# A change to a kernel

A Trainium2 kernel in Tile. Each change is traced through the code before it is run; then its result is given, and at the end why.

## The inputs

From the reference program:

~~~python
D_MODEL = 1024
BATCH = 1
SEQ = 2048
DEPTH = 1
ATTN_HEADS = 8
ATTN_KV_HEADS = 2
HEAD_DIM = 64
ATTN_GROUP = ATTN_HEADS // ATTN_KV_HEADS
ATTN_WIDTH = ATTN_HEADS * HEAD_DIM
KV_WIDTH = ATTN_KV_HEADS * HEAD_DIM
ROT_DIM = HEAD_DIM // 4
ROPE_THETA = 500000.0
IDX_HEADS = 4
IDX_DIM = 64
TOPK_MAX = 256
Q_BLOCK = 128
SSM_HEADS = 16
SSM_HEAD_DIM = 64
SSM_WIDTH = SSM_HEADS * SSM_HEAD_DIM
SSM_GROUPS = 4
SSM_HEADS_PER_GROUP = SSM_HEADS // SSM_GROUPS
SSM_STATE = 64
CONV_K = 4
CHUNK = 128
CONV_WIDTH = SSM_WIDTH + 2 * SSM_GROUPS * SSM_STATE
N_BRANCH = 2
EPS = 1e-6
SPLIT_SIZES = (ATTN_WIDTH, KV_WIDTH, KV_WIDTH, ATTN_WIDTH,
               IDX_HEADS * IDX_DIM, IDX_DIM, IDX_HEADS,
               SSM_WIDTH, SSM_WIDTH, SSM_GROUPS * SSM_STATE, SSM_GROUPS * SSM_STATE, SSM_HEADS,
               N_BRANCH * D_MODEL)
IN_WIDTH = sum(SPLIT_SIZES)
SPLIT_OFFSETS = tuple(int(o) for o in np.cumsum(SPLIT_SIZES)[:-1])
_drawn_inputs = setup_inputs
def setup_inputs(seed: int = 0) -> dict:
    key = jax.random.key(seed)
    ks = jax.random.split(key, 16)
    f32 = jnp.float32
    x = jax.random.normal(ks[0], (BATCH, SEQ, D_MODEL), f32)
    offset = jax.random.randint(ks[1], (BATCH, 1), 0, 4096, dtype=jnp.int32)
    positions = jnp.arange(SEQ, dtype=jnp.int32)[None, :] + offset
    norm_w = 1.0 + 0.02 * jax.random.normal(ks[2], (DEPTH, D_MODEL), f32)
    w_in = jax.random.normal(ks[3], (DEPTH, D_MODEL, IN_WIDTH), f32) * D_MODEL ** -0.5
    gate_bias = 0.01 * jax.random.normal(ks[4], (DEPTH, N_BRANCH * D_MODEL), f32)
    conv_w = jax.random.normal(ks[5], (DEPTH, CONV_K, CONV_WIDTH), f32) * CONV_K ** -0.5
    conv_b = 0.01 * jax.random.normal(ks[6], (DEPTH, CONV_WIDTH), f32)
    u = jax.random.uniform(ks[7], (DEPTH, SSM_HEADS), f32)
    dt0 = jnp.exp(u * (jnp.log(0.1) - jnp.log(0.001)) + jnp.log(0.001))
    dt_bias = dt0 + jnp.log(-jnp.expm1(-dt0))
    a_log = jnp.log(jax.random.uniform(ks[8], (DEPTH, SSM_HEADS), f32, 1.0, 16.0))
    d_skip = 1.0 + 0.1 * jax.random.normal(ks[9], (DEPTH, SSM_HEADS), f32)
    ssm_norm_w = 1.0 + 0.02 * jax.random.normal(ks[10], (DEPTH, SSM_WIDTH), f32)
    w_branch_a = jax.random.normal(ks[11], (DEPTH, ATTN_WIDTH, D_MODEL), f32) * ATTN_WIDTH ** -0.5
    w_branch_b = jax.random.normal(ks[12], (DEPTH, SSM_WIDTH, D_MODEL), f32) * SSM_WIDTH ** -0.5
    w_out = jax.random.normal(ks[13], (DEPTH, D_MODEL, D_MODEL), f32) * D_MODEL ** -0.5
    final_norm_w = 1.0 + 0.02 * jax.random.normal(ks[14], (D_MODEL,), f32)
    return {"x": x, "positions": positions, "norm_w": norm_w, "w_in": w_in, "gate_bias": gate_bias,
            "conv_w": conv_w, "conv_b": conv_b, "dt_bias": dt_bias, "a_log": a_log, "d_skip": d_skip,
            "ssm_norm_w": ssm_norm_w, "w_branch_a": w_branch_a, "w_branch_b": w_branch_b,
            "w_out": w_out, "final_norm_w": final_norm_w}
def setup_inputs(seed=0):
    import zlib
    import numpy as np
    out = dict(_drawn_inputs(seed))
    spreads = {}
    factors = {'norm_w': 3.604,
     'gate_bias': 27.472,
     'conv_b': 26.036,
     'ssm_norm_w': 94.564,
     'final_norm_w': 23.659,
     'd_skip': 27.241}
    for name, (base, spread) in spreads.items():
        noise = np.random.default_rng([zlib.crc32(name.encode()), seed]).standard_normal(out[name].shape)
        drawn = base * np.exp(spread * noise) if base else spread * noise
        out[name] = __import__('jax').numpy.asarray(drawn.astype(out[name].dtype))
    for name, factor in factors.items():
        out[name] = (out[name] * factor).astype(out[name].dtype)
    return out
~~~

## The kernel

This version passes the check below. Parts that the changes do not touch are left out, as marked.

~~~python
import math
from contextlib import ExitStack
import numpy as _np
import concourse.bass as bass
import concourse.tile as tile
from concourse import mybir
from concourse.masks import make_identity
FT = mybir.dt.float32
F16 = mybir.dt.float16
BF = mybir.dt.bfloat16
I32 = mybir.dt.int32
U8 = mybir.dt.uint8
# ... lines 13 to 16 left out
PSUM = bass.MemoryType.PSUM
DRAM = bass.MemoryType.DRAM
P = 128
S = 2048
D = 1024
NT = S // P
KC = D // P
H = 8
G = 2
HD = 64
IH = 4
NH = 16
SG = 4
TOPK = 256
EPS = 1e-6
C_Q, C_K, C_V, C_ZA, C_QI = 0, 512, 640, 768, 1280
# ... lines 33 to 38 stand in the diff
    for g in gens:
        yield from g
def _nothing():
    pass
def _run_all(gen):
    while True:
        try:
            next(gen)
        except StopIteration as e:
            return e.value
def _take(gen, n):
    for _ in range(n):
        try:
            yield next(gen)
        except StopIteration:
            return
def _pace(gen, t):
    while t > 0:
        try:
            w = next(gen)
        except StopIteration:
# ... lines 60 to 64 left out
def _zip(a, b, na, nb):
    ia = ib = 0
    la = lb = True
    while la or lb:
        if la and (not lb or ia * nb <= ib * na):
            try:
                w = next(a)
                ia += 1
                yield w
            except StopIteration:
                la = False
        elif lb:
            try:
                w = next(b)
                ib += 1
                yield w
            except StopIteration:
                lb = False
def interleave(main, sides):
    total = max(1e-9, main[1])
    done, pos = 0.0, [0.0] * len(sides)
    for w in main[0]:
        done += w
        for k, (gen, ln) in enumerate(sides):
            while pos[k] is not None and pos[k] < ln * done / total:
                try:
                    pos[k] += next(gen)
                except StopIteration:
                    pos[k] = None
    for k, (gen, ln) in enumerate(sides):
        if pos[k] is not None:
            for _ in gen:
                pass
T_MIN = 16.0
# ... lines 99 to 107 stand in the diff
    def pool(name, bufs, **kw):
        return ctx.enter_context(tc.tile_pool(name=name, bufs=bufs, **kw))
    x_d = a["x"][0]
    w_d = a["w_in"][0]
    cst = pool("cst", 1)
    dram = pool("dram", 1, space=DRAM)
    sm = pool("sm", 4)
    xctx = ExitStack()
    xp = xctx.enter_context(tc.tile_pool(name="xp", bufs=1))
    xsctx = ExitStack()
    xs = xsctx.enter_context(tc.tile_pool(name="xs", bufs=1))
    psc = ExitStack()
    psA = psc.enter_context(tc.tile_pool(name="psA", bufs=3, space=PSUM))
    psT = psc.enter_context(tc.tile_pool(name="psT", bufs=3, space=PSUM))
    psL = psc.enter_context(tc.tile_pool(name="psL", bufs=2, space=PSUM))
    def accps(shape, dt=FT):
# ... lines 124 to 157 left out
    wsc = cst.tile([P, 2 * 32], I32, name="wsc")
    wns = cst.tile([P, 32, KC], FT, name="wns")
    def pow2(f2, name):
        t = sm.tile([P, 1], I32, name=name + "t", tag="p2t")
# ... lines 162 to 164 left out
        V.tensor_scalar(t, f2.bitcast(I32), 23, None, OP.logical_shift_right)
# ... lines 166 to 172 left out
    def rsqrt(v, n, name, pool_):
# ... lines 174 to 176 left out
        yi = y.bitcast(I32)
        V.tensor_scalar(h, v, -0.5, None, OP.mult)
        V.tensor_scalar(yi, v.bitcast(I32), 1, None, OP.logical_shift_right)
        V.tensor_scalar(yi, yi, -1.0, float(0x5F3759DF), OP.mult, OP.add)
        for _ in range(3):
# ... lines 182 to 185 left out
    def weights_g(src, n, kc, fold, mxf, name, stage, wp, wtag, junk=None):
        st = stage.tile([P, kc, n], FT, name=name + "w", tag="st")
        o = 0
        for sr in (src if isinstance(src, list) else [src]):
            SP.dma_start(st[:, :, o:o + sr.shape[1]], sr.rearrange("(c p) n -> p c n", p=P))
# ... lines 191 to 196 left out
        A.activation(lo if junk is None else junk, st, AF.Square, accum_out=ac)
# ... lines 198 to 206 left out
        if fold is not None:
            ns = wns[:, len(used) - 1, :kc]
            V.tensor_scalar(ns, fold, s, None, OP.mult)
            sc = [ns[:, c:c + 1] for c in range(kc)]
        else:
            sc = [s] * kc
        for c in range(kc):
            PL.tensor_scalar(hi[:, c], st[:, c], sc[c], 0.0, OP.mult, OP.add)
            V.scalar_tensor_tensor(lo[:, c], st[:, c], sc[c], hi[:, c], OP.mult, OP.subtract)
            yield 0.45
        return hi, lo, s, inv
    def weights(*args):
        return _run_all(weights_g(*args))
    MARK("rope")
    cs = xp.tile([P, NT, 16], FT, name="cs")
    sn = xp.tile([P, NT, 16], FT, name="sn")
    with tc.tile_pool(name="pr", bufs=1) as pr:
        posi = pr.tile([P, NT], I32, name="posi")
        SP.dma_start(posi, a["positions"][0].rearrange("(i p) -> p i", p=P))
        posf = pr.tile([P, NT], FT, name="posf")
        V.tensor_copy(posf, posi)
        inv_freq = _np.float32(500000.0) ** (-_np.arange(0, 16, 2, dtype=_np.float32) / _np.float32(16))
        ang = pr.tile([P, NT, 8], FT, name="ang")
        for j in range(8):
            V.tensor_scalar(ang[:, :, j], posf, float(inv_freq[j]), None, OP.mult)
        kk = pr.tile([P, NT, 8], FT, name="kk")
# ... lines 233 to 235 left out
        for _ in range(4):
# ... lines 237 to 244 left out
        ab = pr.tile([P, NT, 8], FT, name="ab")
        V.scalar_tensor_tensor(ab, ang, -1.0, ang, OP.mult, OP.max)
        V.tensor_scalar(ab, ab, -1.0, math.pi / 2, OP.mult, OP.add)
        A.activation(cs[:, :, 0:8], ab, AF.Sin)
        V.tensor_copy(cs[:, :, 8:16], cs[:, :, 0:8])
    xh = xp.tile([P, KC, S], F16, name="xh")
    xl = xp.tile([P, KC, S], F16, name="xl")
    def xbatch(ts, p0):
        MARK("xT")
        n = len(ts)
        ss = p0.tile([P, n], FT, name="ssb")
        th = [p0.tile([P, D], F16, name="th") for _ in ts]
        for k in range(n):
            A.activation(th[k], xts[k], AF.Square, accum_out=ss[:, k:k + 1])
        V.tensor_scalar(ss, ss, 2.0 ** -20 / D, EPS * 2.0 ** -20, OP.mult, OP.add)
        rs = rsqrt(ss, n, "xb", p0)
        tl = [p0.tile([P, D], F16, name="tl") for _ in ts]
        for k, i in enumerate(ts):
# ... lines 263 to 272 left out
    def xtile(i, p0):
# ... lines 274 to 281 left out
        A.activation(th, xt, AF.Square, accum_out=ss)
# ... lines 283 to 298 left out
    def proj(ps, i, hi, lo, first=True, last=True):
        tk = slice(i * P, (i + 1) * P)
# ... lines 301 to 304 left out
    def rope(t, nh, i, pool_, k=1):
        r1 = pool_.tile([P, k, nh, 16], FT, name="r1", tag=f"r1_{nh}", bufs=1)
        r2 = pool_.tile([P, k, nh, 16], FT, name="r2", tag=f"r2_{nh}", bufs=1)
        c_, s_ = cs[:, i:i + k, None, :], sn[:, i:i + k, None, :]
# ... lines 309 to 321 left out
    dts = xs.tile([P, NT, NH], FT, name="dts")
    acm = xs.tile([P, NT, NH], FT, name="acm")
    fst = xs.tile([P, NT, NH], FT, name="fst")
    dec = xs.tile([P, NT, NH // 2], FT, name="dec")
    acr = dram.tile([NT * NH, P], FT, name="acr")
    ecr = dram.tile([NT * NH, P], FT, name="ecr")
    W = {}
    def dt_steps(b, pd):
        MARK("dt")
        while "dt" not in W:
# ... lines 332 to 334 left out
        bs = slice(4 * b, 4 * b + 4)
# ... lines 336 to 405 left out
    def projT(ps, b, hi, lo, m):
        tk = slice(b * 512, (b + 1) * 512)
        ms = slice(m * P, (m + 1) * P)
# ... lines 409 to 416 left out
    def load_bc(pr2, ws):
        MARK("ssdW")
        w = yield from weights_g([w_d[:, C_BB + 128 * pr2:C_BB + 128 * pr2 + 128], w_d[:, C_CB + 128 * pr2:C_CB + 128 * pr2 + 128]],
                                 256, KC, nw, mxn, f"bc{pr2}", ws, wpB, "w0")
        W["bc", pr2] = w[0], w[1], conv_scale(w[3], 8 + pr2, 2, 2, f"cwb{pr2}")
    def load_x(g, ws):
        MARK("ssdW")
        w = yield from weights_g(w_d[:, C_XB + 256 * g:C_XB + 256 * g + 256], 256, KC, nw, mxn, f"x{g}", ws, wpB, f"w{1 + 2 * (g % 2)}")
        W["x", g] = w[0], w[1], conv_scale(w[3], 2 * g, 2, 1, f"cwx{g}")
    def load_z(g, ws):
        MARK("ssdW")
        w = yield from weights_g(w_d[:, C_ZB + 256 * g:C_ZB + 256 * g + 256], 256, KC, nw, mxn, f"z{g}", ws, wpB, f"w{2 + 2 * (g % 2)}")
# ... lines 429 to 433 left out
    def load_i(c0, n, key, tag, ws):
        MARK("ssdW")
        hi, lo, _, _ = yield from weights_g(w_d[:, c0:c0 + n], n, KC, nw, mxn, key, ws, wpB, tag)
        W[key] = hi, lo
    def load_dt(ws, wp):
        MARK("dt")
        hi, lo, _, inv = yield from weights_g(w_d[:, C_DT:C_DT + NH], NH, KC, nw, mxn, "dt", ws, wp, "wd")
# ... lines 441 to 506 left out
    def scan(u):
# ... lines 508 to 511 left out
        st = Sbd[gl]
        if b == 0:
            V.memset(st, 0.0)
        ssq = sp.tile([P, 4], FT, name="ssq")
        hs = slice(4 * g, 4 * g + 4)
        gp = slice(gl * HD, (gl + 1) * HD)
        D_ = {}
        def stage_a(k):
            MARK("ssd")
            c = 4 * b + k
            tk = slice(k * P, (k + 1) * P)
# ... lines 523 to 527 left out
            PE.matmul(pcb, bt[gp, tk], dd[gp, gl, tk], start=True, stop=True)
# ... lines 529 to 543 left out
        def stage_c(k):
# ... lines 545 to 551 left out
            for j in range(2):
                PE.matmul(py[:, j], e0[:, j], st[:, j], start=False, stop=(j == 1))
            if c < NT - 1:
# ... lines 555 to 557 left out
                for j in range(2):
                    for hf in range(2):
                        r = slice(hf * 64, (hf + 1) * 64)
                        V.scalar_tensor_tensor(st[r, j, r], st[r, j, r], dec[r, c, 2 * g + j:2 * g + j + 1], pst[r, j, r], OP.mult, OP.add)
# ... lines 562 to 565 left out
            A.activation(sj, zu[:, k], AF.Square, accum_out=ssq[:, k:k + 1])
# ... lines 567 to 589 left out
        next(tl_, None)
        stage_a(0)
        yield 1
        for k in range(4):
            if k < 2:
                for _ in range(2):
                    if next(tl_, None) is not None:
                        yield 0.5
            else:
                next(tl_, None)
# ... lines 600 to 609 left out
    def need(key):
        while key not in W:
            next(wst[0], None)
    NI = IH * HD + HD + IH
    ictx = ExitStack()
    wpB = ictx.enter_context(tc.tile_pool(name="wpB", bufs=1))
    if True:
        with tc.tile_pool(name="p0", bufs=4) as p0, tc.tile_pool(name="wsS", bufs=2) as wsS:
            gb, gx = load_bc(0, wsS), load_x(0, wsS)
            next(gb)
# ... lines 620 to 623 left out
            next(gx)
            next(gb)
            xbatch(range(4), p0)
            _run_all(gb)
            _run_all(gx)
        ra_ = dict(reuse_waits="tile")
        with tc.tile_pool(name="cp", bufs=2, **ra_) as cp, tc.tile_pool(name="bcp", bufs=2, **ra_) as bcp, \
                tc.tile_pool(name="xzp", bufs=2, **ra_) as xzp, tc.tile_pool(name="sp", bufs=2, **ra_) as sp:
            ectx = ExitStack()
            wsB = ectx.enter_context(tc.tile_pool(name="wsB", bufs=1, **ra_))
            p0b = ectx.enter_context(tc.tile_pool(name="p0b", bufs=1, **ra_))
            pd = ectx.enter_context(tc.tile_pool(name="pd", bufs=1, **ra_))
            xt_ = lambda *ts: _chain(*(xtile(i, p0b) for i in ts))
            wst = [_chain(load_z(0, wsB), load_x(1, wsB), load_z(1, wsB))]
            def x_stream():
                yield from xt_(4, 5)
                yield from dt_steps(0, pd)
                for b in range(1, 4):
                    yield from xt_(*range(max(6, 4 * b), 4 * b + 4))
                    X.add(b)
                    yield from dt_steps(b, pd)
            xst = x_stream()
            for u in range(-1, 15):
# ... lines 647 to 650 left out
                else:
                    while ("dt", u // 2 % 4) not in W:
                        next(xst, None)
                    sides.append((scan(u), 11))
                while (u + 1) // 2 % 4 not in X:
                    next(xst, None)
                if u == 5:
                    wst[0] = _chain(load_bc(1, wsB), load_x(2, wsB), load_z(2, wsB), load_x(3, wsB), load_z(3, wsB))
                    next(wst[0], None)
# ... lines 660 to 663 left out
                if u == 14:
                    wst[0] = _chain(load_i(C_QI, 256, "iq", "w0", wsB), load_i(C_QI + 256, NI - 256, "ik", "w1", wsB))
                    sides.append((_pace(wst[0], tm), tm))
                    gz = projs(15)
                    interleave((_take(gz, 2), 10.2), sides)
                    need("ik")
                    interleave((gz, 10.4), [(scan(15), SC15)])
                else:
                    interleave((projs(u + 1), tm), sides)
            _run_all(TAIL.pop(0))
            ectx.close()
    psc.close()
    psA = psc.enter_context(tc.tile_pool(name="psA1", bufs=4, space=PSUM, reuse_waits="tile"))
    psT = psc.enter_context(tc.tile_pool(name="psT1", bufs=2, space=PSUM, reuse_waits="tile"))
    psL = psc.enter_context(tc.tile_pool(name="psL1", bufs=2, space=PSUM, reuse_waits="tile"))
    MARK("idx")
    kv = pool("kv", 1, side="right", reuse_waits="tile")
# ... lines 681 to 688 left out
    kctx = ExitStack()
    kx = kctx.enter_context(tc.tile_pool(name="kx", bufs=1, side="right", reuse_waits="tile"))
    p1 = ictx.enter_context(tc.tile_pool(name="p1", bufs=2, reuse_waits="tile"))
    kih = kx.tile([P, S], F16, name="kih")
    kil = kx.tile([P, S], F16, name="kil")
    wix = kx.tile([P, NT, IH], FT, name="wix")
    qix = dram.tile([NT, P, IH * P], F16, name="qix")
    if True:
        late = _nothing
        for i in range(NT):
# ... lines 699 to 712 left out
            def late(i=i, hl=hl):
# ... lines 714 to 716 left out
                qt = p1.tile([P, IH, P], F16, name="qt")
                A.copy(qt, pp[:, 0:4])
                V.tensor_copy(kih[:, i * P:(i + 1) * P], pp[:, 4])
                V.tensor_copy(kil[:, i * P:(i + 1) * P], pp[:, 5])
                SP.dma_start(qix[i], qt.rearrange("p h t -> p (h t)"))
        late()
    kihd, kild = dram.tile([P, S], F16, name="kihd"), dram.tile([P, S], F16, name="kild")
    wixd = dram.tile([P, NT, IH], FT, name="wixd")
# ... lines 725 to 729 left out
    xr_ = xctx.enter_context(tc.tile_pool(name="xr_", bufs=1, reuse_waits="tile"))
    ev = xctx.enter_context(tc.tile_pool(name="ev", bufs=2, reuse_waits="tile"))
    wpA = xctx.enter_context(tc.tile_pool(name="wpA", bufs=2, reuse_waits="tile"))
    wsA = xctx.enter_context(tc.tile_pool(name="wsA", bufs=1, reuse_waits="tile"))
    MARK("topk")
# ... lines 735 to 737 left out
    msk = dram.tile([NT, P, S], BF, name="msk")
    tie = junkp.tile([P, S], FT, name="tie")
    PL.iota(tie, pattern=[[1, S]], base=1, channel_multiplier=0, allow_small_or_imprecise_dtypes=True)
    V.tensor_scalar(tie, tie, -TINY, None, OP.mult)
    cbias = cst.tile([P, P], FT, name="cbias")
    V.memset(cbias, 0.0)
    PL.affine_select(cbias, cbias, pattern=[[-1, P]], compare_op=OP.is_ge, fill=-BIG, base=0, channel_multiplier=1)
    cmask = cst.tile([P, P], BF, name="cmask")
    V.memset(cmask, 0.0)
    PL.affine_select(cmask, cmask, pattern=[[-1, P]], compare_op=OP.is_ge, fill=-(2.0 ** 60), base=0, channel_multiplier=1)
    ysc = junkp.tile([P, S], FT, name="ysc")
    kz = cst.tile([P, 4, NT], FT, name="kz")
    SP.dma_start(kz, a["rank"])
    cneg = cst.tile([P, 1], FT, name="cneg")
    V.memset(cneg, -(2.0 ** 60))
    nsel = cst.tile([P, NT], FT, name="nsel")
# ... lines 754 to 769 stand in the diff
                ps = lgps([P, 512])
                PE.matmul(ps[:, :c1 - c0], qt[:, h], kih[:, c0:c1], start=True, stop=False)
                PE.matmul(ps[:, :c1 - c0], qt[:, h], kil[:, c0:c1], start=False, stop=True)
                r = lp.tile([P, 512], FT, name="r", tag="r")
                A.activation(r[:, :c1 - c0], ps[:, :c1 - c0], AF.Relu)
                V.scalar_tensor_tensor(sc[:, c0:c1], r[:, :c1 - c0], wix[:, i, h:h + 1],
                                       tie[:, c0:c1] if h == 0 else sc[:, c0:c1], OP.mult, OP.add,
                                       accum_out=s1[:, c0 // 512:c0 // 512 + 1] if h == IH - 1 else None)
                yield 0.6
    def causal(i, sc):
# ... lines 780 to 786 stand in the diff
        sct = {}
# ... lines 788 to 816 stand in the diff
        V.tensor_tensor(std, mean, mean, OP.mult)
        V.tensor_tensor(s2, s2, rn, OP.mult)
        V.tensor_tensor(s2, s2, std, OP.subtract)
        V.tensor_scalar(s2, s2, 1e-30, None, OP.max)
# ... lines 821 to 827 stand in the diff
        V.tensor_tensor(SS[:, 2], kz[:, 1, ts], cs[:, 0], OP.mult)
        V.tensor_scalar(SS[:, 3:4], cs, -252.5, None, OP.mult)
        V.tensor_copy(SS[:, 5:6], SS[:, 3:4])
        V.tensor_tensor(zz[:, 0], std[:, 0], kz[:, 0, ts], OP.mult)
        V.tensor_tensor(zz, zz, mean, OP.add)
        lo, hi, fl, fh = (SS[:, k:k + 1] for k in range(4))
        thr = XX[:, 0:1]
        def bc_(t, k):
            return t.to_broadcast([P, k, ng])
# ... lines 837 to 844 stand in the diff
                V.reciprocal(t1, t1)
                V.tensor_tensor(t2, t2, fl, OP.mult)
                V.tensor_tensor(t1, t1, t2, OP.mult)
                V.tensor_tensor(XX[:, 0:2], bc_(t1, 2), bc_(lo, 2), OP.add)
            else:
                if ps_ == "M":
                    V.tensor_tensor(t1, lo, zz, OP.max)
                else:
                    V.tensor_scalar(t1, lo, TINY if ps_ == "P" else -2049 * TINY, None, OP.max)
# ... lines 854 to 869 stand in the diff
            V.copy_predicated(SS, MM, XX)
            MMp = None if ps_ == "N" else MM
        V.reciprocal(cs, cs)
        cand = lp.tile([P, ng, 9], FT, name="cand", tag="cand")
        V.tensor_copy(cand[:, :, 0], hi[:, 0])
        for k, i in enumerate(tiles):
# ... lines 876 to 882 stand in the diff
        oh = lp.tile([P, ng, 9], FT, name="oh", tag="oh")
        V.tensor_tensor(oh, kz[:, 2, None, 0:9].to_broadcast([P, ng, 9]), t1[:, 0, :, None].to_broadcast([P, ng, 9]), OP.is_equal)
        V.tensor_reduce(t2[:, 0], oh, axis=AX.X, op=OP.add)
        V.tensor_tensor(oh, oh, cand, OP.mult)
        V.tensor_reduce(t1[:, 0], oh, axis=AX.X, op=OP.add)
        V.tensor_scalar(t2, t2, 1e38, -1e38, OP.mult, OP.add)
        V.tensor_tensor(t1, t1, t2, OP.add)
        for k, i in enumerate(tiles):
# ... lines 891 to 906 stand in the diff
    gd = dram.tile([NT, P, 2 * D], FT, name="gd")
    KHt = [kv.tile([P, S], F16, name=f"KH{g}") for g in range(G)]
    K2t = [kv.tile([P, S], F16, name=f"K2{g}") for g in range(G)]
    Vt = kv.tile([P, NT, G, 130], F16, name="Vt")
    V.memset(Vt, 1.0)
    jkS = xr_.tile([P, KC, 256], I8, name="jkS")
    def sect(c0, n, name):
        return weights_g(w_d[:, c0:c0 + n], n, KC, nw, mxn, name, wsA, wpA, "w", jkS)
    class gates:
        def __init__(self, k):
            self.k = k
        def prep(self):
            k = self.k
            self.hi, self.lo, _, inv_g = yield from sect(C_GT + 256 * k, 256, f"gt{k}")
            self.gi = cst.tile([P, 1], FT, name=f"gi{k}")
            V.tensor_scalar(self.gi, inv_g, 2.0 ** -10, None, OP.mult)
            self.gb = ev.tile([P, 256], FT, name="gb", bufs=1)
            SP.dma_start(self.gb, a["gate_bias"][:, 256 * k:256 * k + 256].to_broadcast([P, 256]))
        def tile(self, i, ps):
            k = self.k
            t = ev.tile([P, 2, 256], FT, name="gt", bufs=3)
            V.scalar_tensor_tensor(t, ps, self.gi, self.gb[:, None, :].to_broadcast([P, 2, 256]), OP.mult, OP.add)
            A.activation(t, t, AF.Tanh, scale=0.5)
            SP.dma_start(gd[i:i + 2, :, 256 * k:256 * k + 256].rearrange("i p n -> p i n"), t)
    class silu_a:
        def __init__(self, k):
            self.k = k
        def prep(self):
            k = self.k
            self.hi, self.lo, _, inv = yield from sect(C_ZA + 256 * k, 256, f"za{k}")
            self.z = cst.tile([P, 1], FT, name=f"zi{k}")
            V.tensor_scalar(self.z, inv, 2.0 ** -11, None, OP.mult)
        def tile(self, i, ps):
            k = self.k
            t = ev.tile([P, 2, 256], FT, name="zt2", tag="gt", bufs=3)
            A.activation(t, ps, AF.Tanh, scale=self.z)
            V.scalar_tensor_tensor(t, t, 1.0, ps, OP.add, OP.mult)
            SP.dma_start(zd[i:i + 2, :, 256 * k:256 * k + 256].rearrange("i p n -> p i n"), t)
    class keys:
        def prep(self):
            self.hi, self.lo, _, self.inv = yield from sect(C_K, 256, "kv")
# ... lines 948 to 951 left out
        def tile(self, i, ps):
            t = ev.tile([P, 2, 4, HD], FT, name="kvt", tag="gt", bufs=3)
            A.activation(t, ps.rearrange("p i (h d) -> p i h d", d=HD), AF.Copy, scale=2.0 ** -15)
            rope(t[:, :, 0:2], 2, i, ev, 2)
            ks = self.kst[0]
            for hf in range(2):
                V.tensor_copy(ks[:, :, :, 0, hf * 64:hf * 64 + 64], t[:, :, 0:2])
            V.tensor_tensor(ks[:, :, :, 1, 0:64], t[:, :, 0:2], ks[:, :, :, 0, 0:64], OP.subtract)
            V.tensor_copy(Vt[:, i:i + 2, :, 0:64], t[:, :, 2:4])
            V.tensor_tensor(Vt[:, i:i + 2, :, 65:129], t[:, :, 2:4], Vt[:, i:i + 2, :, 0:64], OP.subtract)
            def late():
                pp = trps([P, G, 2, 2, P], F16)
                for g in range(G):
                    for j in range(2):
                        for k in range(2):
                            PE.transpose(pp[:, g, j, k], ks[:, k, g, j], id16)
                    V.tensor_copy(KHt[g][:, i * P:(i + 2) * P].rearrange("p (k t) -> p k t", k=2), pp[:, g, 0])
                    A.copy(K2t[g][:, i * P:(i + 2) * P].rearrange("p (k t) -> p k t", k=2), pp[:, g, 1])
            return late
    class queries:
        def __init__(self, k):
            self.k = k
        def prep(self):
            k = self.k
            self.hi, self.lo, _, inv_q = yield from sect(C_Q + 256 * k, 256, f"q{k}")
# ... lines 977 to 979 left out
        def tile(self, i, ps):
            k = self.k
            t = ev.tile([P, 2, 4, HD], FT, name="qt2", tag="gt", bufs=3)
            A.activation(t, ps.rearrange("p i (h d) -> p i h d", d=HD), AF.Copy, scale=2.0 ** -15)
            rope(t, 4, i, ev, 2)
            SP.dma_start(qd[i:i + 2, :, 256 * k:256 * k + 256].rearrange("i p n -> p i n"), t.rearrange("p i h d -> p i (h d)"))
    def project(secs):
        preps = [sec.prep() for sec in secs]
        for _ in preps[0]:
            pass
        late = _nothing
        for k, sec in enumerate(secs):
            nxt = preps[k + 1] if k + 1 < len(secs) else iter(())
            if k == 0:
                next(nxt)
                next(nxt)
            for i in range(0, NT, 2):
                MARK("sect")
                ps = accps([P, 2, 256])
                for h in range(2):
# ... lines 1000 to 1003 left out
                    if i + h < 10:
                        next(nxt, None)
                    if i + h in (9, 13) and k + 2 < len(secs):
                        next(preps[k + 2])
                    yield 2.6
        late()
    qsc = []
    kvs = keys()
    zas = [silu_a(k) for k in range(2)]
    secs = [gates(k) for k in range(8)] + zas + [kvs] + [queries(k) for k in range(2)]
    ptk = project(secs)
    interleave((_take(ptk, NTK), NTK * 2.6), [(topk_stream(), TK)])
    def prep(src, kc, fold_, mxf, name, dst, n0, wsF, od=None):
        acs = sm.tile([P, 2], FT, name=name + "a", tag="wac2")
        sts = []
        for q_ in range(2):
            st = wsF.tile([P, kc, 256], FT, name=f"{name}{q_}w", tag="st")
            SP.dma_start(st, src[:, n0 + 256 * q_:n0 + 256 * q_ + 256].rearrange("(c p) n -> p c n", p=P))
            sts.append(st)
        yield 1
        for q_ in range(2):
# ... lines 1025 to 1030 stand in the diff
            V.tensor_tensor(ac, ac, mxf, OP.mult)
        pf = trps([P, 1])
        PE.matmul(pf, ones, ac, start=True, stop=True)
        f2 = sm.tile([P, 1], FT, name=name + "f", tag="wf2")
        V.tensor_copy(f2, pf)
        s, inv = pow2(f2, name)
        if fold_ is not None:
            ns = wns[:, len(used) - 1, :kc]
            V.tensor_scalar(ns, fold_, s, None, OP.mult)
            sc = [ns[:, c:c + 1] for c in range(kc)]
        else:
            sc = [s] * kc
        for q_ in range(2):
            cs_ = slice(n0 + 256 * q_, n0 + 256 * q_ + 256)
            d = dst
            if od is not None:
                d = [wsF.tile([P, kc, 256], F16, name=f"wod{k}", bufs=1) for k in range(2)]
                cs_ = slice(0, 256)
            for c in range(kc):
                PL.tensor_scalar(d[0][:, c, cs_], sts[q_][:, c], sc[c], 0.0, OP.mult, OP.add)
                V.scalar_tensor_tensor(d[1][:, c, cs_], sts[q_][:, c], sc[c], d[0][:, c, cs_], OP.mult, OP.subtract)
                yield 1
            if od is not None:
                for k in range(2):
                    SP.dma_start(od[:, k, :, n0 + 256 * q_:n0 + 256 * q_ + 256], d[k])
# ... lines 1056 to 1061 stand in the diff
        V.tensor_tensor(mzf, zas[0].z, zas[1].z, OP.max)
        V.tensor_tensor(mzf, mzf, mzf, OP.mult)
        for nh in range(2):
            _, inv_pa = yield from prep(a["w_branch_a"][0], 4, zf, mzf, f"pa{nh}", wpa, 512 * nh, wsF)
            s_pb, inv_pb = yield from prep(a["w_branch_b"][0], KC, snw, mxs, f"pb{nh}", wpb, 512 * nh, wsF)
            t = cst.tile([P, 1], FT, name=f"ra{nh}")
            V.tensor_scalar(t, inv_pa, s_pb, 2.0 ** 16, OP.mult, OP.mult)
            V.tensor_scalar(t, t, kvs.inv, None, OP.mult)
            ra.append(t)
            V.tensor_scalar(fold[:, 4 * nh:4 * nh + 4], inv_pb.to_broadcast([P, 4]), 2.0 ** -12, None, OP.mult)
        V.tensor_tensor(mfo, fold[:, 0:1], fold[:, 4:5], OP.max)
        V.tensor_tensor(mfo, mfo, mfo, OP.mult)
    od = dram.tile([P, 2, KC, D], F16, name="od")
    def output_weights(wsF):
        for nh in range(2):
            _, inv_o = yield from prep(a["w_out"][0], KC, fold, mfo, f"wo{nh}_", None, 512 * nh, wsF, od)
            io.append(inv_o)
    kctx.close()
    wb = pool("wb", 1, side="right", reuse_waits="tile")
    fold = wb.tile([P, KC], FT, name="fold")
    mfo = wb.tile([P, 1], FT, name="mfo")
    zf = wb.tile([P, 4], FT, name="zf")
# ... lines 1084 to 1090 stand in the diff
    V.tensor_reduce(nb, ne, axis=AX.X, op=OP.add)
    pn = trps([P, 1])
    PE.matmul(pn, ones, nb, start=True, stop=True)
    V.tensor_scalar(bad, pn, 0.5, None, OP.is_gt)
    xctx.close()
    MARK("wfin")
    psc.close()
    psL = pool("psL2", 3, space=PSUM, reuse_waits="tile")
    psO = pool("psO", 2, space=PSUM, reuse_waits="tile")
    psT = pool("psT2", 1, space=PSUM, reuse_waits="tile")
    psF = pool("psF", 2, space=PSUM, reuse_waits="tile")
    wf = pool("wf", 1, reuse_waits="tile")
    fi = at = pw = None
    def lgps2(shape):
        return psL.tile(shape, FT, name="lg2", tag="lg2")
    def trps2(shape, dt=FT):
        return psT.tile(shape, dt, name="tr2", tag="tr2")
    def fips(shape):
        return psF.tile(shape, FT, name="fi2", tag="fi2")
    wout = [wf.tile([P, KC, D], F16, name=f"wo{k}") for k in range(2)]
    fnw = wf.tile([P, D], FT, name="fnw")
    def rowscale(src, n, name, pool_):
        am = pool_.tile([P, 1], FT, name=name + "m", tag="rsm")
        V.tensor_reduce(am, src, axis=AX.X, op=OP.max, apply_absolute_value=True)
        t = pool_.tile([P, 1], I32, name=name + "t", tag="rs1")
        s = pool_.tile([P, 1], I32, name=name + "s", tag=name + "s")
        v = pool_.tile([P, 1], I32, name=name + "v", tag=name + "v")
        V.tensor_scalar(t, am.bitcast(I32), 23, None, OP.logical_shift_right)
# ... lines 1119 to 1124 left out
    def split_T(src, s, dst, nb, pool_):
        for hl in range(2):
            t = pool_.tile([P, nb * P], F16, name="sp", tag=f"sp{hl}_{nb}", bufs=1)
# ... lines 1128 to 1189 left out
    def att_B(i):
# ... lines 1191 to 1198 left out
        def pv():
            g, j, ph, pl = pend.pop(0)
            if j == 0:
                po[g] = [psO.tile([P, 2, 256], FT, name="po", tag="po") for _ in range(2)]
# ... lines 1203 to 1217 left out
        for g, j in steps:
            MARK("attB")
            js = slice(j * P, (j + 1) * P)
            hs = slice(4 * g, 4 * g + 4)
# ... lines 1222 to 1238 left out
        while pend:
# ... lines 1240 to 1246 left out
        yield from split_T(oaf, s_a, oT, 4, at)
        oTs[i] = (oT, va)
    def fin_M(i, fi):
        rows = slice(i * P, (i + 1) * P)
# ... lines 1251 to 1256 left out
        for nh in range(2):
            cs_ = slice(512 * nh, 512 * nh + 512)
# ... lines 1259 to 1282 left out
        yield from split_T(mg, s_m, mT, KC, fi)
        st_[-1 - i] = (mT, v_m)
    def fin_O(i, fi):
        rows = slice(i * P, (i + 1) * P)
# ... lines 1287 to 1290 left out
        for nh in range(2):
            cs_ = slice(512 * nh, 512 * nh + 512)
# ... lines 1293 to 1303 left out
        s1 = fi.tile([P, 1], FT, name="s1")
        sq = fi.tile([P, D], BF, name="sq", bufs=1)
        A.activation(sq, xr, AF.Square, accum_out=s1)
        V.tensor_scalar(s1, s1, 1.0 / D, EPS, OP.mult, OP.add)
        rs = rsqrt(s1, 1, "fr", fi)
# ... lines 1309 to 1314 left out
    def fin_stream():
        for i in range(NT):
            while i not in oTs:
                yield None
            mg_ = fin_M(i, fi)
            if i == 0:
                yield from mg_
            else:
                yield from _zip(mg_, fin_O(i - 1, fi), 24, 16)
        yield from fin_O(NT - 1, fi)
    def attention(first):
        nonlocal fi, at, pw
        with tc.tile_pool(name="fi", bufs=2, reuse_waits="tile") as fi, tc.tile_pool(name="at", bufs=2, reuse_waits="tile") as at, \
                tc.tile_pool(name="pw", bufs=3, reuse_waits="tile") as pw:
            fs = fin_stream()
            wt = [max(tB(i), T_MIN) for i in range(NT)]
            rate = (NT - 1) * T_FIN / sum(wt)
            for _ in att_A(0):
                pass
            for i in range(NT):
                sides = [(_pace(fs, rate * wt[i]), rate * wt[i])]
                if i + 1 < NT:
                    sides.append((att_A(i + 1), tA(i + 1)))
                interleave((att_B(i), tB(i)), sides)
# ... lines 1339 to 1343 left out
            for _ in fs:
                pass
    attention(True)
    def exact_topk(gp):
        nonlocal kih, kil, wix, tie, lgps
        lgps = lgps2
        kih = gp.tile([P, S], F16, name="kih2", bufs=1)
        kil = gp.tile([P, S], F16, name="kil2", bufs=1)
        wix = gp.tile([P, NT, IH], FT, name="wix2", bufs=1)
        tie = gp.tile([P, S], FT, name="tie2", bufs=1)
        SP.dma_start(kih, kihd)
        SP.dma_start(kil, kild)
        SP.dma_start(wix, wixd)
        PL.iota(tie, pattern=[[1, S]], base=1, channel_multiplier=0, allow_small_or_imprecise_dtypes=True)
        V.tensor_scalar(tie, tie, -TINY, None, OP.mult)
        left = gp.tile([P, S], FT, name="left", bufs=1)
        PL.iota(left, pattern=[[-1, S]], base=S, channel_multiplier=0, allow_small_or_imprecise_dtypes=True)
        qts.clear()
        for i in range(2, NT):
            n = (i + 1) * P
            x = gp.tile([P, S], FT, name="xsc", tag="xsc", bufs=1)
# ... lines 1365 to 1371 stand in the diff
            V.memset(u, 0)
            V.memset(m, -2147483648)
            for b in range(31, -1, -1):
                bit = (1 << b) if b < 31 else -2147483648
                V.tensor_scalar(cand, u, bit, None, OP.bitwise_or)
                V.tensor_tensor(thr, cand, m, OP.bitwise_xor)
                V.tensor_scalar(jk[:, :n], x[:, :n], thr.bitcast(FT), 0.0, OP.is_ge, OP.add, accum_out=cnt)
                V.tensor_scalar(ge, cnt, 256.0, None, OP.is_ge)
                V.scalar_tensor_tensor(u, ge, b, u, OP.logical_shift_left, OP.bitwise_or)
                if b == 31:
                    V.tensor_scalar(m, u, 31, 0x7FFFFFFF, OP.arith_shift_right, OP.bitwise_xor)
                    V.tensor_scalar(m, m, -2147483648, None, OP.bitwise_or)
            V.tensor_tensor(thr, u, m, OP.bitwise_xor)
            T = thr.bitcast(FT)
            V.tensor_scalar(jk[:, :n], x[:, :n], T, 0.0, OP.is_gt, OP.add, accum_out=cnt)
            V.tensor_scalar(nd, cnt, -1.0, 256.0, OP.mult, OP.add)
            V.scalar_tensor_tensor(y[:, :n], x[:, :n], T, left[:, :n], OP.is_equal, OP.mult)
            V.memset(t, 0.0)
            for b in range(11, -1, -1):
                V.tensor_scalar(t, t, 2.0 ** b, None, OP.add)
                V.tensor_scalar(jk[:, :n], y[:, :n], t, 0.0, OP.is_ge, OP.add, accum_out=cnt)
                V.tensor_tensor(cnt, cnt, nd, OP.is_lt)
                V.scalar_tensor_tensor(t, cnt, -(2.0 ** b), t, OP.mult, OP.add)
            V.tensor_scalar(y[:, :n], y[:, :n], t, -(2.0 ** 60), OP.is_lt, OP.mult)
            mk = gp.tile([P, S], BF, name="mk2", tag="mk2", bufs=1)
            V.scalar_tensor_tensor(mk[:, :n], x[:, :n], T, y[:, :n], OP.is_le, OP.mult)
            SP.dma_start(msk[i, :, :n], mk[:, :n])
    with tc.If(nc.values_load(bad[0:1, 0:1], min_val=0, max_val=1) > 0):
        with tc.tile_pool(name="gp", bufs=2) as gp:
            exact_topk(gp)
        attention(False)
    if dbg is not None:
        dbg.update(locals())
def _rank():
# ... lines 1406 to 1414 stand in the diff
        "ssm_norm_w", "w_branch_a", "w_branch_b", "w_out", "final_norm_w"]
def kernel(**inputs):
    import concourse.bacc as _bacc
    from concourse.bass_utils import run_bass_kernel_spmd as _run
    nc = _bacc.Bacc("TRN2", target_bir_lowering=False, num_devices=1)
    arrays, aps = {}, {}
    for name in _INS:
        v = _np.ascontiguousarray(inputs[name])
        arrays["in_" + name] = v
        aps[name] = nc.dram_tensor("in_" + name, v.shape, mybir.dt.from_np(v.dtype), kind="ExternalInput").ap()
    for name, f in CONSTS.items():
        v = f()
        arrays["in_" + name] = v
        aps[name] = nc.dram_tensor("in_" + name, v.shape, FT, kind="ExternalInput").ap()
    o = nc.dram_tensor("out_x", (S, D), FT, kind="ExternalOutput").ap()
    with tile.TileContext(nc) as tc:
# ... lines 1431 to 1433 left out
    return r.results[0]["out_x"].reshape(1, S, D)
~~~

## The check

Each version is built for the chip and then run in the instruction-level simulator with its race detector on. The run must end, and the outputs must be finite and agree with the reference within bounds. A version can fail by a data race, a semaphore race, a deadlock, NaN or inf, wrong values, a read of memory that it has not written, or a refusal by the build. The simulator fills memory that was never written with NaN and refuses most reads of bytes that still belong to an earlier tile. Tile gives a tile its slot at its first write; tiles of one tag take their slots in the order in which the code first writes them, while other ready work may be reordered; a deadlock over slots is found when the kernel is built.

## Change 1, to the kernel above

~~~diff
--- before.py
+++ after.py
@@ -33,6 +33,9 @@
 C_ZB, C_XB, C_BB, C_CB, C_DT, C_GT = 1604, 2628, 3652, 3908, 4164, 4180
 TINY = 2.0 ** -126
 BIG = 3.0e38
+LANES = [[([15, 6], [15]), ([13, 7], [13]), ([11, 9], [11])],
+         [([14, 5], [14]), ([12, 8], [12]), ([10, 4, 3, 2], [10])]]
+ORDER = [0, 1] + [i for lane in LANES for tiles, _ in lane for i in tiles]
 def MARK(label):
     pass
 def _chain(*gens):
@@ -99,9 +102,11 @@
 SC15 = 8.5
 TK = 360.0
 NTK = 160
-DVE0 = 1000.0
-T_OPS = 1.5
+LAG0 = 12
+LAGB = 6
+LANE1 = 20
 T_CNT = 4.0
+F_FIN = 1.5
 def hybrid_block(ctx, tc, a, out, dbg=None):
     nc = tc.nc
     V, A, PL, PE, SP = nc.vector, nc.scalar, nc.gpsimd, nc.tensor, nc.sync
@@ -754,16 +759,16 @@
     V.memset(nsel, 0.0)
     bad = cst.tile([P, 1], I32, name="bad")
     qts = {}
-    def load_q(i, lp):
+    def load_q(i, lp, ln):
         if i not in qts:
-            qts[i] = lp.tile([P, IH, P], F16, name="qs", tag="qs")
+            qts[i] = lp.tile([P, IH, P], F16, name="qs", tag=f"qs{ln}")
             SP.dma_start(qts[i].rearrange("p h t -> p (h t)"), qix[i])
         return qts[i]
-    def scores(i, sc, lp, s1):
+    def scores(i, sc, lp, s1, nxt=NT, ln=0):
         n = (i + 1) * P
-        qt = load_q(i, lp)
-        if i + 1 < NT:
-            load_q(i + 1, lp)
+        qt = load_q(i, lp, ln)
+        if nxt < NT:
+            load_q(nxt, lp, ln)
         for c0 in range(0, n, 512):
             c1 = min(n, c0 + 512)
             for h in range(IH):
@@ -780,7 +785,7 @@
         n = (i + 1) * P
         V.tensor_tensor(sc[:, n - P:n], sc[:, n - P:n], cbias, OP.add)
     NPASS = "PNM" + 10 * "L"
-    def topk_group(tiles, scp, lp):
+    def topk_group(tiles, onA, after, ln, scp, lp):
         ng = len(tiles)
         def st(name, w=1, dt=FT, **kw):
             return lp.tile([P, w, ng], dt, name=name, tag=name, **kw)
@@ -788,29 +793,22 @@
         s1 = lp.tile([P, ng, 4], FT, name="s1", tag="s1")
         s2 = st("s2")
         V.memset(s1, 0.0)
-        sca = scp.tile([P, 46 * P], FT, name="sca", tag="sca")
+        sca = scp.tile([P, 23 * P], FT, name="sca", tag="sca")
         off = 0
         for k, i in enumerate(tiles):
             sct[i] = sca[:, off:off + (i + 1) * P]
             off += (i + 1) * P
-            yield from scores(i, sct[i], lp, s1[:, k])
+            yield from scores(i, sct[i], lp, s1[:, k], tiles[k + 1] if k + 1 < ng else after, ln)
             MARK("topk")
             A.activation(jkA[:, :(i + 1) * P], sct[i], AF.Square, accum_out=s2[:, 0, k:k + 1])
             causal(i, sct[i])
-        load = [DVE0, 0.0]
-        onA = {}
-        for i in sorted(tiles, reverse=True):
-            n = (i + 1) * P
-            e = 0 if load[0] + n / 0.96 + 150 <= load[1] + n / 1.2 + 330 else 1
-            load[e] += (n / 0.96 + 150) if e == 0 else (n / 1.2 + 330)
-            onA[i] = e == 1
         rn, cs, cf, cg = st("rn"), st("cs"), st("cf"), st("cg")
         for k, i in enumerate(tiles):
             n = (i + 1) * P
             V.memset(rn[:, 0, k:k + 1], 1.0 / n)
-            V.memset(cs[:, 0, k:k + 1], 2.0 if onA[i] else 1.0)
-            V.memset(cf[:, 0, k:k + 1], n - (505.0 if onA[i] else 252.5))
-            V.memset(cg[:, 0, k:k + 1], n - (513.0 if onA[i] else 256.5))
+            V.memset(cs[:, 0, k:k + 1], 2.0 if i in onA else 1.0)
+            V.memset(cf[:, 0, k:k + 1], n - (505.0 if i in onA else 252.5))
+            V.memset(cg[:, 0, k:k + 1], n - (513.0 if i in onA else 256.5))
         mean, std, zz = st("mean"), st("std"), st("zz")
         V.tensor_reduce(mean[:, 0], s1, axis=AX.X, op=OP.add)
         V.tensor_tensor(mean, mean, rn, OP.mult)
@@ -821,7 +819,7 @@
         rs = rsqrt(s2[:, 0], ng, "tk", lp)
         V.tensor_tensor(std[:, 0], rs, s2[:, 0], OP.mult)
         SS, XX = st("SS", 6), st("XX", 6)
-        ts = slice(tiles[0], tiles[-1] + 1)
+        ts = slice(ORDER.index(tiles[0]), ORDER.index(tiles[0]) + ng)
         V.memset(SS, 0.0)
         V.scalar_tensor_tensor(SS[:, 0:1], std, -12.0, mean, OP.mult, OP.add)
         V.scalar_tensor_tensor(SS[:, 1:2], std, 7.0, mean, OP.mult, OP.add)
@@ -837,8 +835,6 @@
         MMp = None
         cnt, t1, t2, hf = st("cnt"), st("t1"), st("t2"), st("hf", 2)
         for ps_ in NPASS:
-            yield T_OPS
-            MARK("topk")
             if ps_ == "L":
                 V.scalar_tensor_tensor(t1, fh, 0.0, fl, OP.min, OP.subtract, reverse1=True)
                 V.tensor_tensor(t2, hi, lo, OP.subtract)
@@ -854,16 +850,16 @@
                 V.tensor_tensor(XX[:, 0:2], bc_(t1, 2), bc_(hi, 2), OP.min)
             for k, i in enumerate(tiles):
                 n = (i + 1) * P
-                if onA[i]:
+                if i in onA:
                     A.activation(jkA[:, :n], sct[i], AF.Sign, bias=thr[:, 0, k:k + 1], scale=-1.0, accum_out=cnt[:, 0, k:k + 1])
                 else:
                     V.tensor_scalar(jkV[:, :n], sct[i], thr[:, 0, k:k + 1], 0.0, OP.is_lt, OP.add, accum_out=cnt[:, 0, k:k + 1])
             if MMp is not None:
                 PL.tensor_scalar(hf, MMp[:, 0:2], 0.5, 0.5, OP.mult, OP.add)
                 PL.tensor_tensor(SS[:, 2:4], SS[:, 2:4], hf, OP.mult)
-            yield T_CNT
+            yield T_CNT * sum(i + 1 for i in tiles) / 22
             MARK("topk")
-            MM = st("MM", 6, I32)
+            MM = st("MM", 6, I32, bufs=4)
             V.tensor_tensor(MM[:, 0:6:2], bc_(cnt, 3), bc_(cg, 3), OP.is_lt)
             V.tensor_tensor(MM[:, 1:6:2], bc_(cnt, 3), bc_(cg, 3), OP.is_ge)
             V.tensor_tensor(XX[:, 2:6], bc_(cf, 4), bc_(cnt, 4), OP.subtract)
@@ -876,7 +872,7 @@
             n = (i + 1) * P
             V.scalar_tensor_tensor(ysc[:, :n], sct[i], hi[:, 0, k:k + 1], sct[i], OP.is_ge, OP.subtract, reverse1=True)
             V.max(cand[:, k, 1:9], ysc[:, :n])
-            yield 2.2 * n / 960
+            yield F_FIN * 2.2 * n / 960
             MARK("topk")
         V.tensor_tensor(t1, SS[:, 5:6], cs, OP.mult)
         V.tensor_scalar(t1, t1, -1.0, 3.5, OP.mult, OP.add)
@@ -891,16 +887,28 @@
             n = (i + 1) * P
             mk = ysc.bitcast(BF)[:, k % 3 * S:(k % 3 + 1) * S] if k % 3 < 2 else lp.tile([P, S], BF, name="mk", tag="mk", bufs=1)
             V.scalar_tensor_tensor(mk[:, :n], sct[i], t1[:, 0, k:k + 1], cneg.to_broadcast([P, n]), OP.is_lt, OP.mult,
-                                   accum_out=nsel[:, i:i + 1])
+                                   accum_out=nsel[:, ts.start + k:ts.start + k + 1])
             SP.dma_start(msk[i, :, :n], mk[:, :n])
-            yield 1.1 * n / 960
+            yield F_FIN * 1.1 * n / 960
             MARK("topk")
-    scp = kctx.enter_context(tc.tile_pool(name="scp", bufs=1, side="right"))
+    scp = kctx.enter_context(tc.tile_pool(name="scp", bufs=2, side="right"))
     lp = kctx.enter_context(tc.tile_pool(name="lp", bufs=2, side="right"))
+    def topk_lane(ln):
+        for _ in range(LANE1 * ln):
+            yield 1.0
+        gr = LANES[ln]
+        for k, (tiles, onA) in enumerate(gr):
+            yield from topk_group(tiles, onA, gr[k + 1][0][0] if k + 1 < len(gr) else NT, ln, scp, lp)
     def topk_stream():
-        for lo_, hi_ in ((2, 9), (9, 13), (13, 16)):
-            yield from topk_group(list(range(lo_, hi_)), scp, lp)
-            yield 8.0
+        done, gens = [0.0, 0.0], [topk_lane(0), topk_lane(1)]
+        while gens[0] or gens[1]:
+            k = 0 if gens[0] and (not gens[1] or done[0] <= done[1]) else 1
+            try:
+                w = next(gens[k])
+                done[k] += w
+                yield w / 2
+            except StopIteration:
+                gens[k] = None
     MARK("sect")
     qd = dram.tile([NT, P, H * HD], FT, name="qd")
     zd = dram.tile([NT, P, H * HD], FT, name="zd")
@@ -1025,6 +1033,8 @@
             jk = dst[1][:, :, n0 + 256 * q_:n0 + 256 * q_ + 256] if od is None else wsF.tile([P, kc, 256], F16, name="wod0", bufs=1)
             A.activation(jk, sts[q_], AF.Square, accum_out=acs[:, q_:q_ + 1])
             yield 1
+        for _ in range(LAGB):
+            yield 1
         ac = sm.tile([P, 1], FT, name=name + "b", tag="wac")
         V.tensor_tensor(ac, acs[:, 0:1], acs[:, 1:2], OP.add)
         if mxf is not None:
@@ -1056,6 +1066,8 @@
         return s, inv
     ra, io = [], []
     def branch_weights(wsF):
+        for _ in range(LAG0):
+            yield 1
         for k in range(2):
             V.tensor_copy(zf[:, 2 * k:2 * k + 2], zas[k].z.to_broadcast([P, 2]))
         mzf = wb.tile([P, 1], FT, name="mzf")
@@ -1084,7 +1096,7 @@
     wpa = [wb.tile([P, 4, D], F16, name=f"wpa{k}") for k in range(2)]
     wpb = [wb.tile([P, KC, D], F16, name=f"wpb{k}") for k in range(2)]
     with tc.tile_pool(name="wsF", bufs=2, side="right", reuse_waits="tile") as wsF:
-        interleave((ptk, (208 - NTK) * 2.6), [(_chain(branch_weights(wsF), output_weights(wsF)), 110)])
+        interleave((ptk, (208 - NTK) * 2.6), [(_chain(branch_weights(wsF), output_weights(wsF)), 98 + LAG0 + 6 * LAGB)])
     ne = sm.tile([P, NT], FT, name="ne")
     V.tensor_tensor(ne, nsel, kz[:, 3], OP.not_equal)
     nb = sm.tile([P, 1], FT, name="nb")
@@ -1365,7 +1377,7 @@
             y = gp.tile([P, S], FT, name="ysc2", tag="ysc2", bufs=1)
             jk = gp.tile([P, S], U8, name="jk2", tag="jk2", bufs=1)
             s1 = gp.tile([P, 4], FT, name="s12", tag="s12")
-            _run_all(scores(i, x, gp, s1))
+            _run_all(scores(i, x, gp, s1, i + 1))
             causal(i, x)
             u, m, cand, thr, ge = (gp.tile([P, 1], I32, name=nm, tag=nm) for nm in ("u", "m", "cand", "thr", "ge"))
             cnt, nd, t = (gp.tile([P, 1], FT, name=nm, tag=nm) for nm in ("cnt2", "nd", "t2_"))
@@ -1406,9 +1418,9 @@
     from statistics import NormalDist
     n = _np.arange(1, S + 1)
     z = [NormalDist().inv_cdf(1 - min(max((TOPK - 3.5) / k, 1e-3), 0.999)) for k in n]
-    r = _np.stack([_np.array(z), n - (TOPK - 3.5)]).reshape(2, NT, P).transpose(2, 0, 1)
+    r = _np.stack([_np.array(z), n - (TOPK - 3.5)]).reshape(2, NT, P).transpose(2, 0, 1)[:, :, ORDER]
     k = _np.arange(NT, dtype=_np.float64)
-    c = _np.broadcast_to(_np.stack([k, -(2.0 ** 60) * _np.maximum((k + 1) * P - TOPK, 0)]), (P, 2, NT))
+    c = _np.broadcast_to(_np.stack([k, -(2.0 ** 60) * _np.maximum((_np.array(ORDER) + 1) * P - TOPK, 0)]), (P, 2, NT))
     return _np.ascontiguousarray(_np.concatenate([r, c], 1), dtype=_np.float32)
 CONSTS = {"rank": _rank}
 _INS = ["x", "positions", "norm_w", "w_in", "gate_bias", "conv_w", "conv_b", "dt_bias", "a_log", "d_skip",
~~~

### Trace

1. The diff in order.
   - Adds `LANES` and `ORDER`. Swaps `DVE0`/`T_OPS` for `LAG0`, `LAGB`, `LANE1`, `F_FIN`.
   - `load_q` uses tags `qs0`/`qs1`; `scores` takes the next tile and the lane.
   - `topk_group` takes `onA`, `after`, `ln`; `sca` shrinks from 46*P to 23*P columns.
   - The computed engine split goes, and `ts` is taken from `ORDER`.
   - `yield T_OPS` goes, the count yield is scaled, and `MM` gets `bufs=4`.
   - The `nsel` column becomes `ts.start + k`, and `scp` gets `bufs=2`.
   - `topk_stream` alternates two lanes.
   - `prep` and `branch_weights` gain empty yields; a side length changes.
   - `exact_topk` passes `i + 1`. `_rank` permutes rows 0, 1 and 3.

2. Coverage. `ORDER` evaluates to [0,1,15,6,13,7,11,9,14,5,12,8,10,4,3,2]: 16 entries, each tile once. Groups start at positions 2, 4, 6, 8, 10 and 12 and are contiguous, so `ts` is 2:4, 4:6, 6:8, 8:10, 10:12, 12:16. Tiles 2 to 15 each get scores and a `msk[i]` write.

3. Does `sca` overflow? Widths in units of P: 15,6 gives 16+7=23; 13,7 gives 14+8=22; 11,9 gives 12+10=22; 14,5 gives 15+6=21; 12,8 gives 13+9=22; 10,4,3,2 gives 11+5+4+3=23. The largest is exactly 23, so every slice lies inside.

4. Are per-tile constants matched after permutation? Rows 0 and 1 end in `[:, :, ORDER]`, so `kz[:, 0, ts]` for the first group holds tiles 15 and 6, in the order of k. Row 3 uses `(_np.array(ORDER) + 1) * P - TOPK`, matching `nsel[:, ts.start + k]`. For tile 4, position 13: n = 640, expected -(2^60)*384. Columns 0 and 1 expect zero (with a sign) and `nsel` is memset to 0. Row 2 stays 0..15, which is what `kz[:, 2, None, 0:9]` compares as a rank. `wix`, `qix` and `msk` still use the true `i`. The exact branch is not triggered by misplaced columns.

5. Engine split. `i in onA` selects the ACT Sign count, whose value is n - 2*gt without ties; `cf` = n - 505 gives 2(gt - 252.5), and `cg` = n - 513 tests gt > 256.5. `cs` = 2 scales `SS[:, 2]` and `SS[:, 3:4]` in step. The DVE side uses 252.5 and 256.5. The same membership test chooses constants and counting engine, so they cannot disagree.

6. Query slots. Lane 0 loads 15 and 6 in the first call. `scores(6)` loads 13 (`after`), needing 15's slot, whose matmuls were traced before. `scores(13)` loads 7 over 6's slot, whose matmuls also came before. The last group gets `after` = NT = 16, so `nxt < NT` is false. Lane 1 has its own tag, hence no lane waits on the other's prefetched but unread query. `qts` keys are disjoint.

7. Can `sca` with two slots close a cycle? Pace of lane 0, group 0: scores 6 chunks*4*0.6 = 14.4, passes 13*4*23/22 = 54.4, finish about 15; it ends near 84. Lane 1 starts at 20 and its first group ends near 98. The next ends are near 165 and 181, then 246 and 267. First writes therefore alternate L0, L1, L0, L1, L0, L1. The third `sca` comes after every accessor of L0's first group in the code, and the fourth after L1's. Whether slots come from a free pool or in rotation, the awaited accessors are earlier instructions.

8. Other tags of `lp`, bufs 2: `s1`, `s2`, `rn`, `cs`, `cf`, `cg`, `mean`, `std`, `zz`, `SS`, `XX`, `cnt`, `t1`, `t2`, `hf`, `cand`, `oh` are made once per group. A lane finishes its group before making the next, so at most two are live, alternating as in step 7. `r` is written and read before its yield. `rs` is consumed at once; the three tile lines of `rsqrt` are left out, but no yield lies inside the call.

9. `MM` lives into the next pass: written in pass p, read by `copy_predicated`, then as `MMp` by GpSimd in pass p+1, before pass p+1's `MM` is made. At most one older tile per lane plus a new one is live: three of four slots. Could a lane make four while the other holds one? The lanes are balanced by `done` with pass weights 3.8 to 4.2, so two is the most between another lane's passes. After the last pass `MMp` has no reader. No cycle. The pass's 0:6:2 and 1:6:2 writes cover all six rows.

10. Shared scratch. `ysc` is written and read by `V.max` before its yield; later it holds bf16 halves for `mk` while the DMA to `msk` runs, and the other lane may write `ysc` next. Both are tracked accesses to one tile, so the write waits for the DMA's completion; the Trainium skill's DMA page says only the full semaphore count means completion, and the wait is generated. For the group of four, k=3 returns to half 0 under the same tracking, and k=2 uses `mk`, bufs 1. `jkA` and `jkV` are write-only junk.

11. Scheduler. In `topk_stream` both generators are truthy until set to None; with lane 1 gone, k is 0, and with lane 0 gone, 1. `interleave` drains a side after main ends, so all groups are traced before `kctx.close()`. The removed `yield T_OPS` carries no wait; it only shifts code order.

12. Lags. In `prep`, `acs` and both `st` tiles stay live across six empty yields. `wac2` and wsF's `st` are made only by this serial chain; `ac`, `pf` and `f2` come after the lag. `pow2` and the `wns` index still run with no yield between. `zas[k].z` and `kvs.inv` come from preps done before step 160 (ten sections of 16), so a delay cannot move a read before its write. 98+12+36 matches six preps.

13. Exact branch: `nxt = i + 1` with lane 0 repeats the old prefetch; at 15, 16 < NT is false.

14. Space. `sca` is 2*23*512 = 23552 bytes, equal to 46*512. `qs1` adds 2*1024 = 2048 bytes; `ng` falls from 7 to 4, so `SS`, `XX`, `cand`, `oh` and `s1` shrink by some 900. `MM` is 4 slots of 96 instead of 2 of 168. Net growth is near 1 KiB; the total cannot be formed from the printed lines. PSUM tags are unchanged. No operand moves to a different kind of memory, and GpSimd still reads only SBUF.

15. Weighing. No fault is found. The riskiest new access is the third `sca` first write over a slot while the other lane is mid-search; it is closed because its lane's `yield from topk_group(...)` finishes every accessor first, and tracked releases order the rest. Left over are the unseen space total and any unseen use of a removed constant. The forecast is that the version passes.

Verdict before the run: it passes the check (chance of passing: 88 in 100).

### Result

The version passed the check.

## Why change 1 passed

A near version deadlocked:

~~~text
DeadlockException: Deadlock detected!
Tile cs_12894 (needed by I-12898, InstMemset from kernel.py::809) is waiting for a slot of tag 'cs' (without tag= or offset=, a tile's tag is its name) of pool 'lp' (bufs=2); all of that tag's slots are held by cs_11000, cs_11513.
Tile cf_12895 (needed by I-12899, InstMemset from kernel.py::810) is waiting for a slot of tag 'cf' (without tag= or offset=, a tile's tag is its name) of pool 'lp' (bufs=2); all of that tag's slots are held by cf_11001, cf_11514.
[cut]
~~~

From that version to this one:

~~~diff
--- before.py
+++ after.py
@@ -892,5 +892,5 @@
             yield F_FIN * 1.1 * n / 960
             MARK("topk")
-    scp = kctx.enter_context(tc.tile_pool(name="scp", bufs=1, side="right"))
+    scp = kctx.enter_context(tc.tile_pool(name="scp", bufs=2, side="right"))
     lp = kctx.enter_context(tc.tile_pool(name="lp", bufs=2, side="right"))
     def topk_lane(ln):
~~~

Two lanes of `topk_group` run alternately, and each keeps its score tile `sca` alive from its scores to its last mask. The line `scp = kctx.enter_context(tc.tile_pool(name="scp", bufs=2, side="right"))` gives each lane a slot. The near version differs only there, with `bufs=1`.

With one slot, lane 1's first `sca` waits until lane 0's first group has finished. Lane 0 cannot finish on its own. Its passes write the shared `jkV` and `jkA`, which lane 1 also writes in between, so tracked write order puts lane 0's later counts behind lane 1's earlier ones. Those need lane 1's `sca`, which likely closes the cycle.

The message fits. The third `cs` finds both slots held by `cs_11000` and `cs_11513`, likely the first groups of the two lanes, and neither reached its last use after `V.reciprocal(cs, cs)`. The message is cut and does not name `sca`, so the `cs` and `cf` waits are likely symptoms.

The rule that a slot frees only after all of a tile's accessors comes from Tile's release tracking and the code. With two slots, the third `sca` is first written only after lane 0's `yield from topk_group(...)` has traced every accessor of its first group.

On a chip. No chip run of this version is shown, and a pass in the simulator leaves that open.

The trace in hindsight. Step 7 decided it: two `sca` slots, alternating first writes, and each awaited group wholly earlier in the code. Recounted, its group ends hold: about 84, 98, 165, 181, 246 and 267.

Step 14 holds in this number: "`SS`, `XX`, `cand`, `oh` and `s1` shrink by some 900". Those five shrink by 384 + 384 + 128 = 896 bytes over two slots, each padded to 32 bytes; the other small tiles bring net growth to about 1 KiB, as the step says.

Step 10 called `jkA` and `jkV` "write-only junk" and did not follow the write order they impose between lanes, which likely makes one slot fatal.

Step 8 on `rsqrt` and step 12 on when `kvs.inv` is ready rested on left-out lines. The result settles the unseen space total and unseen uses of removed constants.

To carry over. When serial groups become interleaved lanes, count the slots of every tile that lives through a whole group against the number of lanes. Then check whether shared scratch, such as a junk output written by both, ties one lane's progress to the other's.
